# A change to a kernel

A Trainium2 kernel in raw Bass. Each change is traced through the code before it is run; then its result is given, and at the end why.

## The inputs

From the reference program:

~~~python
D_MODEL = 2048
BATCH = 1
SEQ = 256
DEPTH = 2
GRID_W = 64
CTX_LEN = 256
N_MIXERS = 2
N_RET_LAYERS = (DEPTH + 1) // 2
N_ATTN_LAYERS = DEPTH // 2
RET_HEADS = 8
RET_DK = D_MODEL // RET_HEADS
RET_DV = 2 * RET_DK
RET_CHUNK = 128
RET_QK_W = RET_HEADS * RET_DK
RET_V_W = RET_HEADS * RET_DV
RET_IN = 2 * RET_QK_W + 2 * RET_V_W
ATTN_HEADS = 16
ATTN_KV_HEADS = 4
ATTN_HEAD_DIM = D_MODEL // ATTN_HEADS
ATTN_GROUP = ATTN_HEADS // ATTN_KV_HEADS
WINDOW = 128
ATTN_BLOCK = 128
ATTN_Q_W = ATTN_HEADS * ATTN_HEAD_DIM
ATTN_KV_W = ATTN_KV_HEADS * ATTN_HEAD_DIM
ATTN_IN = 2 * ATTN_Q_W + 2 * ATTN_KV_W
ROPE_BASE = 10000.0
EPS = 1e-6
NEG_INF = -1e30
DEPTH_2 = 1
MEM_LEN = 256
HEAD_DIM = 128
MOBA_HEADS = 8
MOBA_BLOCK = 256
MOBA_TOPK = 3
MOBA_Q_CHUNK = 16
DIL_CONFIGS = ((128, 1), (512, 4), (2048, 16))
DIL_HEADS_PER_GROUP = 4
MEM_HEADS = 4
MEM_HEAD_DIM = 256
ROPE_THETA = 10000.0
RMS_EPS = 1e-6
NEG = -1e30
N_BRANCH = 3
W_A = MOBA_HEADS * HEAD_DIM
def setup_inputs(seed=0):
    out = dict(first_inputs(seed))
    for name, value in second_inputs(seed + 1).items():
        if name != "x":
            out[name + "_2"] = value
    return out
def setup_inputs(seed=0):
    import zlib
    import numpy as np
    out = dict(_drawn_inputs(seed))
    spreads = {}
    factors = {'ada_b': 5.337,
     'ret_norm_gain': 2.804,
     'attn_q_gain': 8.0,
     'attn_k_gain': 8.0,
     'attn_sink': 8.0,
     'norm_in_g_2': 6.421,
     'norm_mem_g_2': 8.0}
    for name, (base, spread) in spreads.items():
        noise = np.random.default_rng([zlib.crc32(name.encode()), seed]).standard_normal(out[name].shape)
        drawn = base * np.exp(spread * noise) if base else spread * noise
        out[name] = __import__('jax').numpy.asarray(drawn.astype(out[name].dtype))
    for name, factor in factors.items():
        out[name] = (out[name] * factor).astype(out[name].dtype)
    return out
~~~

## The kernel

This version passes the check below. Parts that the changes do not touch are left out, as marked.

~~~python
from contextlib import ExitStack
import numpy as np
import concourse.bass as bass
from concourse import mybir
F32, F32R, BF16 = mybir.dt.float32, mybir.dt.float32r, mybir.dt.bfloat16
ALU, ACT = mybir.AluOpType, mybir.ActivationFunctionType
AX = mybir.AxisListType
P = 128
D_MODEL = 2048
KT = D_MODEL // P
L = 256
T = 2 * L
DEPTH = 2
RET_HEADS, RET_DK, RET_DV = 8, 256, 512
RET_Q, RET_V = RET_HEADS * RET_DK, RET_HEADS * RET_DV
ATTN_HEADS, ATTN_KV, HEAD = 16, 4, 128
# ... lines 17 to 34 left out
BANKS = 8
SLOTS = 4
# ... lines 37 to 39 left out
def columns(sizes):
    at, out = 0, {}
    for name, n in sizes:
        out[name] = (at, n)
        at += n
    return out, at
PARAMS, PARAMS_N = columns([
    ("gain0", KT), ("gain1", KT), ("ada_b0", MOD_TILES), ("ada_b1", MOD_TILES), ("ret_gain", RET_V // P),
# ... lines 48 to 54 stand in the diff
    p = np.arange(P)
    t = np.arange(L)
    tables = np.zeros((P, TABLES_N), f32)
    def put(name, value):
        at, n = TABLES[name]
# ... lines 60 to 67 stand in the diff
        ang = pos.astype(f32) * inv[:, None]
        sign = np.where(p % (2 * half) < half, -1.0, 1.0).astype(f32)[:, None]
        return np.cos(ang).astype(f32), (np.sin(ang) * sign).astype(f32)
    row, col = np.broadcast_to(t // GRID_W, (P, L)), np.broadcast_to(t % GRID_W, (P, L))
    cr, sr = rope(row, 64)
    cc, sc = rope(col, 64)
    rope0 = np.concatenate([cr, cc, sr, sc], 1)
    rope1 = np.concatenate(rope(np.where(p[:, None] < HEAD // 2, row, col), 32), 1)
    rope2 = np.concatenate(rope(np.broadcast_to(t, (P, L)), 64), 1)
    i = p[:, None] + P * np.arange(2)[None, :]
    delta = i[:, :, None] - t[None, None, :]
    mask1 = np.zeros((P, 2, T), f32)
    mask1[:, :, :L] = np.where(np.abs(delta) <= WINDOW, 0.0, NEG)
    causal = np.where(delta >= 0, 0.0, NEG)
    dilated = [np.where((delta >= 0) & (delta <= w) & (delta % d == 0), 0.0, NEG) for w, d in DIL]
# ... lines 83 to 89 stand in the diff
        for k in range(0, k_tiles, 8):
            out.append((what, name, 0, k, 8, n0, P))
    def ada(layer, n):
        for k in range(0, KT, 4):
            out.append((("ada", layer, n), "ada_w", layer, k, 4, n * 2 * P, 2 * P))
    def values(what, name, n0, c):
        out.append((what, name, 0, 2 * c, 2, n0, 512))
# ... lines 97 to 144 left out
        for name, part in (("mo_k", 1), ("mo_q", 0), ("mo_z", 3)):
# ... lines 146 to 148 left out
        for name, part in (("di_k", 1), ("di_q", 0), ("di_v", 2)):
# ... lines 150 to 154 left out
        for name, part in (("me_q", 0), ("me_z", 1)):
# ... lines 156 to 158 left out
    for pair in range(KT // 2):
# ... lines 160 to 163 left out
        for j in range(2):
            tile(("pa", pair, j), "w_proj_a_2", n0 + j * P, 8)
            tile(("ga", pair, j), "w_in_2", at_g + n0 + j * P)
            tile(("pm", pair, j), "w_proj_m_2", n0 + j * P, 8)
            tile(("gm", pair, j), "w_in_2", at_g + 2 * D_MODEL + n0 + j * P)
# ... lines 169 to 171 left out
STREAM = stream_order()
CHUNKS = len(STREAM)
# ... lines 174 to 179 stand in the diff
    def up(self, *what, by=1):
        self.n += by
        self.values[what] = self.n
        return self.sem, by
    def at(self, *what):
        return self.sem, self.known.get(what, 1)
# ... lines 186 to 203 left out
    def up(self, *what):
        return self.sems[self.of(*what)], 1
    def at(self, *what):
        b, n = self.known.get(what, (0, 1))
        return self.sems[b], n
# ... lines 209 to 216 left out
class Signals:
    def __init__(self, nc, ctx, known):
        def sem(name):
            return ctx.enter_context(nc.semaphore(f"s_{name}"))
        self.hi, self.lo, self.mm = sem("hi"), sem("lo"), sem("mm")
        self.raw = [sem(f"raw{i}") for i in range(SLOTS)]
        self.load = {name: sem(f"load_{name}") for name in LOADS}
        self.banks = Banks([sem(f"emptied{b}") for b in range(BANKS)], known.get("banks", {}))
# ... lines 225 to 229 left out
class Memory:
    def __init__(self, nc, ctx):
        def sb(name, shape, dt=F32):
            return ctx.enter_context(nc.sbuf_tensor(name, shape, dt))
        self.psum = [ctx.enter_context(nc.psum_tensor(f"bank{b}", [P, 512], F32)) for b in range(BANKS)]
        self.raw = [sb(f"raw{s}", [P, CHUNK]) for s in range(SLOTS)]
        self.w_hi = [sb(f"w_hi{s}", [P, CHUNK], F32R) for s in range(SLOTS)]
        self.w_lo = [sb(f"w_lo{s}", [P, CHUNK], F32R) for s in range(SLOTS)]
        self.res = sb("res", [P, KT, T])
        self.h_hi = sb("h_hi", [P, KT, T], F32R)
        self.h_lo = sb("h_lo", [P, KT, T], F32R)
        self.rstd = sb("rstd", [P, T])
        self.ones_mean = sb("ones_mean", [P, P])
        self.eps = sb("eps", [P, 1])
        self.par = sb("par", [P, PARAMS_N])
        self.tab = sb("tab", [P, TABLES_N])
        self.sq = [sb(f"sq{i}", [P, T]) for i in range(2)]
        self.sq_sum = sb("sq_sum", [P, T])
        self.mod = [sb(f"mod{i}", [P, MOD_TILES, 2]) for i in range(DEPTH)]
# ... lines 249 to 258 stand in the diff
            def place(name, shape, dt=F32):
                offset = at[0]
                size = int(np.prod(shape[1:])) * (2 if dt == BF16 else 4)
# ... lines 262 to 264 left out
        sb = stage()
        self.qk = sb("qk", [P, 4, T])
        self.vg = sb("vg", [P, 8, T])
        self.decay = sb("decay", [P, 2, T])
        self.s_ctx = sb("s_ctx", [P, 2, T])
        self.s_lat = sb("s_lat", [P, 2, L])
        self.o_hi = sb("o_hi", [P, 4, T], F32R)
        self.o_lo = sb("o_lo", [P, 4, T], F32R)
        self.tmp = [sb(f"tmp{i}", [P, L]) for i in range(2)]
        self.o_rstd = sb("o_rstd", [P, T])
# ... lines 275 to 282 stand in the diff
        self.mem_k = self.qk[:, :, :].rearrange("p a (b c) -> p (a b) c", c=L)
# ... lines 284 to 286 left out
        sb = stage()
        self.a_q = sb("a_q", [P, GROUP, L])
        self.a_k = sb("a_k", [P, ATTN_KV, T])
        self.a_v_all = sb("a_v_all", [P, 4, ATTN_KV * HEAD])
        self.a_v = sb("a_v", [P, 4, P])
        self.nsq = [sb(f"a_sq{i}", [P, T]) for i in range(2)]
        self.nrstd = [sb(f"a_rstd{i}", [P, T]) for i in range(2)]
# ... lines 294 to 296 left out
        self.a_pt = sb("a_pt", [P, 4, L])
# ... lines 298 to 304 stand in the diff
        self.h_t1 = [self.a_s[i // 2][:, i % 2, :] for i in range(4)]
        sb = stage()
# ... lines 307 to 311 left out
        self.mask2 = sb("b_mask", [P, MASK2_N], BF16)
# ... lines 313 to 328 left out
        at, size = PARAMS[name]
        return self.par[:, at + k:at + k + n] if n else self.par[:, at:at + size]
    def table(self, name):
        at, size = TABLES[name]
        return self.tab[:, at:at + size]
def flat(x):
    return x.rearrange("p a b -> p (a b)")
def diff(m, mt, shift):
    at = TABLES["diff"][0] + DIFF0 - P * mt + shift
    return m.tab[:, at:at + L]
def sync_program(nc, m, s, d):
    sp = nc.sync
# ... lines 341 to 348 stand in the diff
        sp.dma_start(d["out"][:, k:k + 4, :], m.res[:, k:k + 4, LAT]).then_inc(s.load["out"], 16)
    sp.wait_ge(s.load["out"], 16 * KT // 4)
def tensor_program(nc, m, s):
    pe = nc.tensor
    banks = s.banks
    ident, ones_parts = m.table("ident"), m.table("sum_parts")
    def bank(*what):
        b = banks.take(*what)
        if banks.times[b] > 1:
# ... lines 358 to 365 stand in the diff
        pe.matmul(out, sh, ml, start=False, stop=False)
        return pe.matmul(out, sl, mh, start=False, stop=stop)
    def tile(what, cols, k_tiles=KT, k0=0, acts=None):
        xh, xl = acts or (m.h_hi, m.h_lo)
        out = bank(*what)[:, 0:cols.stop - cols.start]
        for first in range(0, k_tiles, 8):
            wh, wl = weights(FIRST[what] + first // 8)
            for k in range(first, first + 8):
                w = slice((k - first) * P, (k - first + 1) * P)
                mm = product(out, (wh[:, w], wl[:, w]), (xh[:, k0 + k, cols], xl[:, k0 + k, cols]),
                             k == 0, k == k_tiles - 1)
            mm.then_inc(s.mm, 1)
    def pair(what, c, cols, acts, k0=0):
        xh, xl = acts
        outs = [bank(*what, j) for j in range(2)]
        wh, wl = weights(c)
        for j in range(2):
            for k in range(4):
                w = slice(k * 2 * P + j * P, k * 2 * P + (j + 1) * P)
                mm = product(outs[j][:, 0:cols.stop - cols.start], (wh[:, w], wl[:, w]),
                             (xh[:, k0 + k, cols], xl[:, k0 + k, cols]), k == 0, k == 3)
        mm.then_inc(s.mm, 1)
    def values_banks(what, tiles):
        return [bank(*what, t) for t in range(tiles)]
    def values_chunk(what, outs, c):
        wh, wl = weights(FIRST[what] + values_chunks[c] if what == ("v", 0) else FIRST[what] + c)
        for t, out in enumerate(outs):
            for k in range(2):
                kk = 2 * c + k
                a, w = slice(t * P, (t + 1) * P), slice(k * 512, (k + 1) * 512)
                mm = product(out[:, :], (m.h_hi[:, kk, a], m.h_lo[:, kk, a]), (wh[:, w], wl[:, w]), kk == 0, kk == KT - 1)
# ... lines 397 to 415 stand in the diff
        out = bank("mean", what)
        pe.wait_ge(*s["sq_sum"].at(what, KT - 1))
        pe.matmul(out[:, 0:cols.stop - cols.start], m.ones_mean[:, :], m.sq_sum[:, cols], start=True, stop=True
                  ).then_inc(*s["meaned"].up(what))
    pe.wait_ge(*s["cond_done"].at())
# ... lines 421 to 429 left out
    pe.wait_ge(*s["h_lo"].at("mem", KT - 1))
    for n in range(8):
# ... lines 432 to 436 left out
        for t in range(2):
            mm = pe.transpose(out[:, t * P:(t + 1) * P], m.tmp[0][:, t * P:(t + 1) * P], ident)
        mm.then_inc(*s["mv_turned"].up(n))
# ... lines 440 to 445 left out
    banks.held = [banks.values["v", 0, t][0] for t in range(4)]
    for c in range(8):
        pe.wait_ge(*s["h_lo"].at(0, 2 * c + 1))
# ... lines 449 to 452 left out
    banks.held = ()
    ada_turn(0, 23)
    for h in range(RET_HEADS):
# ... lines 456 to 462 left out
        for mt in range(2):
            for dt in range(2):
                mm = pe.matmul(outs[mt][:, :], m.qk[:, 2 + dt, L + mt * P:L + (mt + 1) * P], m.qk[:, dt, :],
                               start=dt == 0, stop=dt == 1)
        mm.then_inc(*s["scored"].up(h, "ctx"))
        for mt in range(2):
            for dt in range(2):
                mm = pe.matmul(outs[2][:, mt * L:(mt + 1) * L], m.qk[:, 2 + dt, mt * P:(mt + 1) * P], m.qk[:, dt, LAT],
                               start=dt == 0, stop=dt == 1)
        mm.then_inc(*s["scored"].up(h, "lat"))
# ... lines 473 to 476 left out
        for j in range(4):
# ... lines 478 to 480 left out
            for mt in range(2):
                mm = pe.matmul(out[:, LAT], m.v[:, mt, dv], m.s_lat[:, mt, :], start=False, stop=mt == 1,
                               skip_group_check=True)
            mm.then_inc(*s["o_out"].up(h, j))
# ... lines 485 to 488 left out
        pe.matmul(out[:, :], m.ones_dv[:, :], m.qk[:, 0, :], start=True, stop=True).then_inc(*s["o_meaned"].up(h))
# ... lines 490 to 514 left out
    for c in range(8):
        pe.wait_ge(*s["h_lo"].at(1, 2 * c + 1))
        values_chunk(("av",), outs, c)
    def norm(what, i):
        out = bank("norm", *what)
        pe.wait_ge(*s["squared"].at(*what))
        pe.matmul(out[:, :], m.ones_head[:, :], m.nsq[i][:, :], start=True, stop=True).then_inc(*s["n_meaned"].up(*what))
    def scores(what, queries, keys, width):
        for qt in range(2):
            qs = slice(qt * P, (qt + 1) * P)
            for a0 in range(0, width, 512):
                out = bank("s", *what, qt, a0)
                for at, n, pairs in keys:
                    if a0 <= at < a0 + 512:
                        for i, (q, k) in enumerate(pairs):
                            mm = pe.matmul(out[:, at - a0:at - a0 + n], q[:, qs], k, start=i == 0, stop=i == len(pairs) - 1)
                mm.then_inc(*s["scored"].up(*what, qt, a0))
    def transposes(what, probs, width):
        pe.wait_ge(*s["probs"].at(*what))
        for kt0 in range(0, width // P, 2):
            out = bank("pt", *what, kt0)
            for kt in range(kt0, kt0 + 2):
                for qt in range(2):
                    at = (kt - kt0) * L + qt * P
                    mm = pe.transpose(out[:, at:at + P], probs[:, qt, kt * P:(kt + 1) * P], ident)
            mm.then_inc(*s["p_turned"].up(*what, kt0))
    def outputs(what, values, pt, width):
        pe.wait_ge(*banks.at("pt", *what, width // P - 2))
        for n, tiles in enumerate(values):
            out = bank("pv", *what, n)
            for kt, v in enumerate(tiles):
                mm = pe.matmul(out[:, LAT], v, pt[:, kt, :], start=kt == 0, stop=kt == len(tiles) - 1)
            mm.then_inc(*s["pv"].up(*what, n))
# ... lines 548 to 558 left out
    for kv in range(ATTN_KV):
# ... lines 560 to 602 left out
    for n in range(2):
        outs = values_banks(("bv", n), 2)
        for c in range(8):
            if n == 0:
                pe.wait_ge(*s["h_lo"].at(2, 2 * c + 1))
# ... lines 608 to 629 left out
    for h in range(DIL_HEADS):
# ... lines 631 to 645 left out
        for j0, k in ((0, 2), (2, 1)):
            out = bank("di_vt", h, j0)
            for j in range(k):
                for t in range(2):
                    at = (j * 2 + t) * P
                    mm = pe.transpose(out[:, at:at + P], m.raw_v[:, j0 + j, t * P:(t + 1) * P], ident)
            mm.then_inc(*s["mv_turned"].up("di", h, j0))
# ... lines 653 to 674 left out
    for p in range(KT // 2):
# ... lines 676 to 678 left out
        for j in range(2):
            tile(("pa", p, j), LAT, 8, Y_A, (m.y_hi, m.y_lo))
            tile(("ga", p, j), LAT)
            tile(("pm", p, j), LAT, 8, Y_M, (m.y_hi, m.y_lo))
# ... lines 683 to 686 left out
    mean("x3", LAT)
def scalar_program(nc, m, s, d):
# ... lines 689 to 704 stand in the diff
        return m.psum[banks.of(*what)]
    def square(what, k, x):
# ... lines 707 to 714 left out
    def ada_part(layer, n):
        ahead(("ada", layer, n), 4)
# ... lines 717 to 723 stand in the diff
    def h_parts(layer, k, h_t):
        t = h_t[k % 4]
# ... lines 726 to 730 left out
        act.activation(m.h_hi[:, k, :], t, ACT.Copy).then_inc(*s["h_hi"].up(layer, k))
    def tanh(what, out, cols=LAT):
        ahead(what)
        done(what)
        act.activation(out, psum(*what)[:, cols], ACT.Tanh, scale=0.5).then_inc(*s["tanh"].up(*what))
    def swap(what, out, x, half, source):
        act.wait_ge(*source)
        for p0 in range(0, P, 2 * half):
            act.activation(out[p0:p0 + half], x[p0 + half:p0 + 2 * half], ACT.Copy)
            i = act.activation(out[p0 + half:p0 + 2 * half], x[p0:p0 + half], ACT.Copy)
        i.then_inc(*s["swapped"].up(*what))
    act.dma_start(m.tab[:, :], d["tables"]).then_inc(s.load["tab"], 16)
# ... lines 743 to 751 stand in the diff
    act.dma_start(m.rope0[:, :, :], d["rope0"].rearrange("p (a b) -> p a b", a=4)).then_inc(s.load["rope0"], 16)
    act.wait_ge(s.load["mem_in"], 16)
    for n in range(4):
        ada_part(0, n)
        for k in range(4 * n, 4 * n + 4):
            square("mem", k, (sq_out(k, SIDE), m.mem_raw[:, k, :]))
    act.dma_start(m.res[:, :, :], d["tokens_in"]).then_inc(s.load["tok"], 16)
    root(("mean", "mem"), s["meaned"].at("mem"), m.rstd[:, SIDE])
    for n in range(4, 8):
        ada_part(0, n)
        for k in range(4 * (n - 4), 4 * (n - 4) + 4):
            act.wait_ge(*s["h_raw"].at("mem", k))
            act.activation(m.h_hi[:, k, SIDE], m.mem_t[k % 4], ACT.Copy).then_inc(*s["h_hi"].up("mem", k))
    act.wait_ge(s.load["tok"], 16)
    act.wait_ge(*s["meaned"].at("mem"))
    for n in range(8):
# ... lines 768 to 772 left out
        act.activation(m.mem_v[:, :, n * P:(n + 1) * P], psum("mv_t", n)[:, LAT].rearrange("p (t c) -> p t c", c=P),
                       ACT.Copy).then_inc(*banks.up("mv_t", n))
# ... lines 775 to 785 left out
    for c in range(8):
        if c < 7:
            h_parts(0, 2 * c + 2, m.h_t0)
            h_parts(0, 2 * c + 3, m.h_t0)
# ... lines 790 to 796 stand in the diff
    act.wait_ge(s.load["kv_out"], 32)
    act.wait_ge(s.mm, FIRST["v", 0] + 32)
    values(("v", 0), 4, m.v)
    for h in range(RET_HEADS):
        last = h == RET_HEADS - 1
        fwd, bwd = h, h + RET_HEADS
# ... lines 803 to 813 left out
        for j in range(4):
            act.wait_ge(*s["o_out"].at(h, j))
            act.activation(m.qk[:, j, :], psum("o", h, j)[:, :], ACT.Square).then_inc(*s["o_squared"].up(h, j))
# ... lines 817 to 819 left out
        for j in range(4):
            act.wait_ge(*s["o_normed"].at(h, j))
            act.activation(m.o_hi[:, j, :], m.g[:, j, :], ACT.Copy).then_inc(*s["o_hi"].up(h, j))
            if last and j < 3:
                ada_part(1, 16 + j)
        if not last:
            what = ("v", h + 1)
            ahead(what, 8)
# ... lines 828 to 834 stand in the diff
                    act.wait_ge(*banks.at("ret_out", h, n, j))
# ... lines 836 to 840 left out
    act.wait_ge(*s["added"].at("ret", RET_HEADS - 1))
    act.dma_start(m.rope1[:, :, :], d["rope1"].rearrange("p (a b) -> p a b", a=2)).then_inc(s.load["attn_tables"], 16)
    act.dma_start(m.mask1[:, :, :], d["mask1"].rearrange("p (a b) -> p a b", a=2)).then_inc(s.load["attn_tables"], 16)
# ... lines 844 to 848 left out
    for c in range(8):
# ... lines 850 to 856 stand in the diff
        act.wait_ge(*source)
# ... lines 858 to 880 left out
    def y_high(what, n, out, g, key):
        act.wait_ge(*banks.at("pv", *what, n))
        act.activation(out, g, ACT.Copy).then_inc(*s["y_hi"].up(*key))
# ... lines 884 to 899 left out
    for kv in range(ATTN_KV):
# ... lines 901 to 903 left out
        act.activation(m.a_v[:, :, :], m.a_v_all[:, :, kv * HEAD:(kv + 1) * HEAD], ACT.Copy).then_inc(*s["v_set"].up("a", kv))
# ... lines 905 to 943 left out
        q_squares(1)
# ... lines 945 to 951 stand in the diff
                    act.wait_ge(*banks.at("attn_out", kv, n, j))
# ... lines 953 to 956 left out
    act.dma_start(m.mask2[:, :], d["mask2"]).then_inc(s.load["block_tables"], 16)
    def h2_parts(c):
        for k in (2 * c, 2 * c + 1):
            act.wait_ge(*s["h_raw"].at(2, k))
            act.activation(m.h_hi[:, k, LAT], m.h_t2[k % 6], ACT.Copy).then_inc(*s["h_hi"].up(2, k))
    h2_parts(0)
    h2_parts(1)
    for n in range(2):
# ... lines 965 to 971 stand in the diff
        transposes(("mo", h), m.b_pt, L)
# ... lines 973 to 982 left out
    for h in range(MOBA_HEADS):
# ... lines 984 to 992 left out
        act.wait_ge(*banks.at("bv", 1, 1))
        act.activation(m.b_v[:, 0, :, :], m.b_v_all[:, :, h * HEAD:(h + 1) * HEAD], ACT.Copy).then_inc(*s["v_set"].up("mo", h))
# ... lines 995 to 1055 left out
    def gate(p, name, j, before):
        if before:
            act.wait_ge(*s["merged"].at(*before))
        ahead((name, p, j))
        done((name, p, j))
# ... lines 1061 to 1073 stand in the diff
    for n in range(KT):
        ahead(("wo", n))
# ... lines 1076 to 1078 left out
def vector_program(nc, m, s):
    dve = nc.vector
# ... lines 1081 to 1096 stand in the diff
        return m.psum[banks.of(*what)]
    def add_square(what, k, cols):
# ... lines 1099 to 1114 left out
    def modulation(layer, n):
        dve.wait_ge(*banks.at("ada_t", layer, n))
        for j in range(2):
            dve.tensor_copy(m.mod_shift[j][:, :], m.mod[layer][:, 0:KT, j])
            i = dve.scalar_tensor_tensor(out=m.mod_scale[j][:, :], in0=m.mod[layer][:, KT:2 * KT, j], scalar=1.0,
                                         in1=m.param(f"gain{layer}"), op0=ALU.add, op1=ALU.mult)
        i.then_inc(*s["mod_scale"].up(layer))
    def modulation_gate(layer):
        dve.wait_ge(*banks.at("ada_t", layer, 23))
        for j in range(2):
            i = dve.tensor_copy(m.mod_gate[j][:, :], m.mod[layer][:, 2 * KT:3 * KT, j])
        i.then_inc(*s["mod_gate"].up(layer))
    def h_raws(layer, c, h_t):
        for k in (2 * c, 2 * c + 1):
            dve.tensor_tensor(h_t[k % 4], m.res[:, k, :], m.rstd[:, :], ALU.mult).then_inc(*s["h_raw"].up(layer, k))
    def h_lows(layer, c, h_t):
        for k in (2 * c, 2 * c + 1):
            dve.wait_ge(*s["h_hi"].at(layer, k))
            dve.tensor_tensor(m.h_lo[:, k, :], h_t[k % 4], m.h_hi[:, k, :].bitcast(F32), ALU.subtract
                              ).then_inc(*s["h_lo"].up(layer, k))
    def rotate(what, x, swapped, cos, sin, own):
        dve.wait_ge(*own)
        dve.wait_ge(*s["swapped"].at(*what))
        dve.tensor_tensor(x, x, cos, ALU.mult)
        dve.tensor_tensor(swapped, swapped, sin, ALU.mult).then_inc(*step.up())
        dve.wait_ge(*step.now())
        dve.tensor_tensor(x, x, swapped, ALU.add).then_inc(*s["roped"].up(*what))
    def silu(what, g, cols=LAT):
        ahead(what)
        dve.wait_ge(*s["tanh"].at(*what))
# ... lines 1145 to 1161 stand in the diff
    dve.wait_ge(*step.now())
    dve.tensor_tensor(lt[0], lt[0], logit, ALU.min).then_inc(*step.up("logit"))
    dve.wait_ge(*s["cond_act"].at("logit"))
    dve.tensor_scalar(lt[0], lt[1], 2.0, None, ALU.add).then_inc(*step.up())
# ... lines 1166 to 1168 left out
    dve.tensor_tensor(lt[0], lt[0], lt[1], ALU.mult).then_inc(*step.up())
    dve.wait_ge(*step.now())
    dve.tensor_tensor(lt[2], lt[0], lt[0], ALU.mult).then_inc(*step.up())
    dve.wait_ge(*step.now())
    dve.tensor_scalar(lt[3], lt[2], 1.0 / (2 * LOG1P_TERMS - 1), None, ALU.mult).then_inc(*step.up())
# ... lines 1174 to 1178 left out
    dve.tensor_scalar(lt[3], lt[3], 1.0, -2.0, ALU.add, op1=ALU.mult).then_inc(*step.up())
    dve.wait_ge(*step.now())
    dve.tensor_tensor(lt[3], lt[3], lt[0], ALU.mult).then_inc(*step.up())
    dve.wait_ge(*step.now())
    dve.scalar_tensor_tensor(out=m.lg[:, :], in0=logit, scalar=0.0, in1=lt[3], op0=ALU.min, op1=ALU.add
                             ).then_inc(*step.up())
# ... lines 1185 to 1192 stand in the diff
        ahead(("ada", 0, n), 4)
        ada_add(0, n)
        for k in range(4 * n, 4 * n + 4):
            add_square("mem", k, SIDE)
    reciprocal(("mean", "mem"), m.rstd[:, SIDE], ("mem",))
    dve.wait_ge(*s["rstd"].at("mem"))
    for n in range(4, 8):
        ahead(("ada", 0, n), 4)
        ada_add(0, n)
        ks = range(4 * (n - 4), 4 * (n - 4) + 4)
        for k in ks:
            dve.scalar_tensor_tensor(out=m.mem_t[k % 4], in0=m.mem_raw[:, k, :], scalar=m.param("mem_gain", k, 1),
                                     in1=m.rstd[:, SIDE], op0=ALU.mult, op1=ALU.mult).then_inc(*s["h_raw"].up("mem", k))
        for k in ks:
            dve.wait_ge(*s["h_hi"].at("mem", k))
            dve.tensor_tensor(m.h_lo[:, k, SIDE], m.mem_t[k % 4], m.h_hi[:, k, SIDE].bitcast(F32), ALU.subtract
                              ).then_inc(*s["h_lo"].up("mem", k))
    for n in range(8):
        ahead(("mk", n))
        done(("mk", n))
        dve.tensor_copy(m.mem_k[:, n, :], psum("mk", n)[:, LAT]).then_inc(*banks.up("mk", n))
# ... lines 1214 to 1216 left out
        dve.tensor_copy(m.tmp[0][:, :], psum("mv", n)[:, LAT]).then_inc(*banks.up("mv", n))
# ... lines 1218 to 1228 left out
    for c in range(8):
        if c < 7:
            h_raws(0, c + 1, m.h_t0)
            h_lows(0, c + 1, m.h_t0)
        if c < 6:
# ... lines 1234 to 1240 stand in the diff
    dve.wait_ge(s.load["rope0"], 16)
    dve.wait_ge(*s["mod_gate"].at(0))
    def add_out(what, tile, sides, stage):
        for side in sides:
            cols = (LAT, SIDE)[side]
            i = dve.scalar_tensor_tensor(out=m.res[:, tile, cols], in0=psum(*what)[:, cols],
# ... lines 1247 to 1249 left out
    for h in range(RET_HEADS):
# ... lines 1251 to 1260 left out
        for mt in range(2):
            dve.wait_ge(*s["roped"].at(h, 2 + mt))
            dve.tensor_scalar(m.tmp[mt][:, :], diff(m, mt, 0), m.nlg[:, bwd:bwd + 1], None, ALU.mult).then_inc(*step.up())
            dve.wait_ge(*step.now())
            dve.scalar_tensor_tensor(out=m.decay[:, mt, SIDE], in0=diff(m, mt, 0), scalar=m.lg[:, fwd:fwd + 1],
                                     in1=m.tmp[mt][:, :], op0=ALU.mult, op1=ALU.min).then_inc(*s["decay_arg"].up(h, mt))
# ... lines 1267 to 1278 left out
        dve.tensor_tensor(m.s_lat[:, :, :], psum("s", h, 2)[:, :].rearrange("p (a b) -> p a b", a=2),
                          m.decay[:, :, SIDE], ALU.mult).then_inc(*banks.up("s", h, 2))
# ... lines 1281 to 1283 left out
        for j in range(4):
            dve.wait_ge(*s["o_squared"].at(h, j))
            dve.scalar_tensor_tensor(out=m.g[:, j, :], in0=psum("o", h, j)[:, :],
                                     scalar=m.half_gain[:, 4 * h + j:4 * h + j + 1], in1=m.g[:, j, :],
                                     op0=ALU.mult, op1=ALU.mult).then_inc(*banks.up("o", h, j))
        dve.tensor_tensor(m.qk[:, 0:4:2, :], m.qk[:, 0:4:2, :], m.qk[:, 1:4:2, :], ALU.add).then_inc(*step.up())
        dve.wait_ge(*step.now())
        dve.tensor_tensor(m.qk[:, 0, :], m.qk[:, 0, :], m.qk[:, 2, :], ALU.add).then_inc(*s["o_summed"].up(h))
# ... lines 1292 to 1298 left out
        for j in range(4):
            dve.tensor_tensor(m.g[:, j, :], m.g[:, j, :], m.o_rstd[:, :], ALU.mult).then_inc(*s["o_normed"].up(h, j))
            dve.wait_ge(*s["o_hi"].at(h, j))
            dve.tensor_tensor(m.o_lo[:, j, :], m.g[:, j, :], m.o_hi[:, j, :].bitcast(F32), ALU.subtract
# ... lines 1303 to 1305 left out
                ada_add(1, 16 + j)
# ... lines 1307 to 1313 stand in the diff
            if last:
# ... lines 1315 to 1321 left out
    ada_add(1, 20)
# ... lines 1323 to 1329 stand in the diff
    h_lows(1, 0, m.h_t1)
# ... lines 1331 to 1335 left out
    for c in range(8):
# ... lines 1337 to 1343 stand in the diff
    def tile_in(what, x, cols=LAT):
        ahead(what)
        done(what)
        dve.tensor_copy(x, psum(*what)[:, 0:cols.stop - cols.start]).then_inc(*banks.up(*what))
# ... lines 1348 to 1361 left out
    def softmax(what, x, width, numbers, mask, sink):
# ... lines 1363 to 1379 left out
        dve.tensor_scalar(neg, top, -1.0, None, ALU.mult).then_inc(*s["shifted"].up(*what))
        dve.wait_ge(*s["exped"].at(*what))
        if sink is not None:
            dve.tensor_tensor(total, total, es, ALU.add).then_inc(*step.up())
# ... lines 1384 to 1389 left out
    def gated(what, n, g, gate_of, out_hi, out_lo, key, low):
# ... lines 1391 to 1395 left out
        dve.tensor_tensor(out_lo, g, out_hi.bitcast(F32), ALU.subtract).then_inc(*s[low].up(*key))
# ... lines 1397 to 1407 left out
    for kv in range(ATTN_KV):
# ... lines 1409 to 1439 left out
        pv(3)
# ... lines 1441 to 1447 stand in the diff
            if last:
# ... lines 1449 to 1452 left out
    def h2_parts(c):
        for k in (2 * c, 2 * c + 1):
            dve.scalar_tensor_tensor(out=m.h_t2[k % 6], in0=m.res[:, k, LAT], scalar=m.param("in_gain", k, 1),
                                     in1=m.rstd[:, LAT], op0=ALU.mult, op1=ALU.mult).then_inc(*s["h_raw"].up(2, k))
        for k in (2 * c, 2 * c + 1):
            dve.wait_ge(*s["h_hi"].at(2, k))
            dve.tensor_tensor(m.h_lo[:, k, LAT], m.h_t2[k % 6], m.h_hi[:, k, LAT].bitcast(F32), ALU.subtract
                              ).then_inc(*s["h_lo"].up(2, k))
    h2_parts(0)
    h2_parts(1)
    for n in range(2):
# ... lines 1464 to 1470 stand in the diff
    rope3 = [m.rope2[:, n, :].unsqueeze(1).broadcast_to([P, 3, L]) for n in range(2)]
    def scaled_in(what, x, scale):
        ahead(what)
        done(what)
        dve.tensor_scalar(x, psum(*what)[:, LAT], scale, None, ALU.mult).then_inc(*banks.up(*what))
# ... lines 1476 to 1518 left out
    def gate(p, name, j, of, first, before):
        z, what, key = m.sig[j], (name, p, j), (p, name, j)
        ahead(what)
        dve.wait_ge(*banks.at(*what))
        dve.scalar_tensor_tensor(out=z, in0=z, scalar=1.0, in1=psum(*of)[:, LAT], op0=ALU.add, op1=ALU.mult
                                 ).then_inc(*banks.up(*of))
        dve.wait_ge(*banks.at(*of))
        if first:
            dve.tensor_scalar(m.merged[j], z, 0.5, None, ALU.mult).then_inc(*s["merged"].up(*key))
        else:
            dve.wait_ge(*s["merged"].at(*before))
# ... lines 1530 to 1542 stand in the diff
            dve.tensor_tensor(m.h_lo[:, k, SIDE], m.merged[j], m.h_hi[:, k, SIDE].bitcast(F32), ALU.subtract
                              ).then_inc(*s["m_lo"].up(k))
    for n in range(KT):
        ahead(("wo", n))
        done(("wo", n))
        dve.tensor_tensor(m.res[:, n, LAT], psum("wo", n)[:, LAT], m.res[:, n, LAT], ALU.add).then_inc(*banks.up("wo", n))
# ... lines 1549 to 1551 left out
    for k in range(KT):
        dve.scalar_tensor_tensor(out=m.res[:, k, LAT], in0=m.res[:, k, LAT], scalar=m.param("final_gain", k, 1),
                                 in1=m.rstd[:, LAT], op0=ALU.mult, op1=ALU.mult).then_inc(*s["final"].up(k))
# ... lines 1555 to 1568 left out
    for c, (_, name, layer, k0, nk, n0, nn) in enumerate(STREAM):
# ... lines 1570 to 1601 left out
~~~

## The check

Each version is built for the chip and then run in the instruction-level simulator with its race detector on. The run must end, and the outputs must be finite and agree with the reference within bounds. A version can fail by a data race, a semaphore race, a deadlock, NaN or inf, wrong values, a read of memory that it has not written, or a refusal by the build. The simulator fills memory that was never written with NaN and refuses most reads of bytes that still belong to an earlier tile.

## Change 1, to the kernel above

~~~diff
--- before.py
+++ after.py
@@ -48,7 +48,7 @@
     ("q_gain", 1), ("k_gain", 1), ("sink", ATTN_HEADS), ("logit", 2 * RET_HEADS), ("cond", 2 * KT),
     ("in_gain", KT), ("mem_gain", KT), ("final_gain", KT)])
 DIFF0 = 384
-TABLES, TABLES_N = columns([("diff", 896), ("ident", P), ("ones", P), ("sum_parts", 2)])
+TABLES, TABLES_N = columns([("diff", 896), ("ident", P), ("sum_parts", 2)])
 MASK2_N = 2 * L + 2 * N_DIL * L
 def shape_constants():
     f32 = np.float32
@@ -60,8 +60,7 @@
         tables[:, at:at + n] = value
     put("diff", np.arange(896)[None, :] - DIFF0 - p[:, None])
     put("ident", np.eye(P))
-    put("ones", 1.0)
-    put("sum_parts", np.stack([(p % 2 == 0) & (p < 4), (p % 2 == 1) & (p < 4)], 1))
+    put("sum_parts", np.stack([p % 32 == 0, p % 32 == 1], 1))
     def rope(pos, half):
         n2 = f32(half)
         inv = f32(ROPE_BASE) ** (-(p % half).astype(f32) / n2)
@@ -83,7 +82,7 @@
     mask2 = np.concatenate([causal.reshape(P, -1), np.stack(dilated, 2).reshape(P, -1)], 1)
     c = np.ascontiguousarray
     return {"tables": tables, "rope0": c(rope0, f32), "rope1": c(rope1, f32), "rope2": c(rope2, f32),
-            "mask1": c(mask1.reshape(P, -1)), "mask2": c(mask2.astype(mybir.dt.np(BF16)))}
+            "mask1": c(mask1.reshape(P, -1).astype(mybir.dt.np(BF16))), "mask2": c(mask2.astype(mybir.dt.np(BF16)))}
 def stream_order():
     out = []
     def tile(what, name, n0, k_tiles=KT):
@@ -174,6 +173,11 @@
 FIRST = {}
 for _c, _b in enumerate(STREAM):
     FIRST.setdefault(_b[0], _c)
+RAW_USE = [b[0][0] == "ada" for b in STREAM]
+SPLIT = [c for c in range(CHUNKS) if not RAW_USE[c]]
+Q = [0]
+for _raw in RAW_USE:
+    Q.append(Q[-1] + (not _raw))
 class Signal:
     def __init__(self, sem, known):
         self.sem, self.known, self.n, self.values = sem, known, 0, {}
@@ -249,10 +253,8 @@
         self.mod_scale = [sb(f"mod_scale{j}", [P, KT]) for j in range(2)]
         self.mod_shift = [sb(f"mod_shift{j}", [P, KT]) for j in range(2)]
         self.mod_gate = [sb(f"mod_gate{j}", [P, KT]) for j in range(2)]
-        self.lg = sb("lg", [P, 2 * RET_HEADS])
-        self.nlg = sb("nlg", [P, 2 * RET_HEADS])
-        self.cond_parts = sb("cond_parts", [P, KT, 4], F32R)
-        self.part = [sb(f"part{i}", [4, L]) for i in range(2)]
+        self.cond = sb("cond", [P, KT, 32])
+        self.part = [sb(f"part{i}", [P, L]) for i in range(2)]
         base = nc.sbuf_base
         def stage():
             at = [base]
@@ -275,8 +277,9 @@
         self.rope0 = sb("r_rope", [P, 4, L])
         self.ones_dv = sb("ones_dv", [P, P])
         self.half_gain = sb("half_gain", [P, RET_V // P])
+        self.lg = sb("lg", [P, 2 * RET_HEADS])
+        self.nlg = sb("nlg", [P, 2 * RET_HEADS])
         self.cond_t = sb("cond_t", [P, KT, 2])
-        self.cond = sb("cond", [P, KT, 2])
         self.lt = [sb(f"lt{i}", [P, 2 * RET_HEADS]) for i in range(4)]
         self.v, self.g = self.vg[:, 0:4, :], self.vg[:, 4:8, :]
         self.mem_raw = self.vg[:, :, :].rearrange("p a (b c) -> p (a b) c", c=L)
@@ -298,7 +301,7 @@
         self.a_s = [sb(f"a_s{i}", [P, 2, T]) for i in range(2)]
         self.a_numbers = [sb(f"a_numbers{i}", [P, 10]) for i in range(2)]
         self.rope1 = sb("a_rope", [P, 2, L])
-        self.mask1 = sb("a_mask", [P, 2, T])
+        self.mask1 = sb("a_mask", [P, 2, T], BF16)
         self.ones_head = sb("a_ones", [P, P])
         self.gains = sb("a_gains", [P, 2])
         self.sinks = sb("a_sinks", [P, GROUP])
@@ -341,8 +344,10 @@
     sp.dma_start(m.par[:, :], d["params"]).then_inc(s.load["par"], 16)
     for c in range(CHUNKS):
         slot = c % SLOTS
-        if c >= SLOTS:
-            sp.wait_ge(s.lo, c - SLOTS + 1)
+        if c >= SLOTS and RAW_USE[c - SLOTS]:
+            sp.wait_ge(s.mm, c - SLOTS + 1)
+        elif c >= SLOTS:
+            sp.wait_ge(s.lo, Q[c - SLOTS] + 1)
         sp.dma_start(m.raw[slot][:, :], d["stream"][c]).then_inc(s.raw[slot], 16)
     for k in range(0, KT, 4):
         sp.wait_ge(*s["final"].at(k + 3))
@@ -358,8 +363,8 @@
             pe.wait_ge(*banks.free(b))
         return m.psum[b]
     def weights(c):
-        pe.wait_ge(s.lo, c + 1)
-        return m.w_hi[c % SLOTS], m.w_lo[c % SLOTS]
+        pe.wait_ge(s.lo, Q[c] + 1)
+        return m.w_hi[Q[c] % SLOTS], m.w_lo[Q[c] % SLOTS]
     def product(out, stat, moving, start, stop):
         (sh, sl), (mh, ml) = stat, moving
         pe.matmul(out, sh, mh, start=start, stop=False)
@@ -397,19 +402,19 @@
         mm.then_inc(s.mm, 1)
     values_chunks = [c + 4 * min(c, 6) for c in range(8)]
     def ada(layer, n):
-        out = bank("ada", layer, n)[0:4, 0:L]
+        out = bank("ada", layer, n)[:, 0:L]
         for c in range(4):
-            wh, wl = weights(FIRST["ada", layer, n] + c)
-            for k in range(4):
-                kk, w = 4 * c + k, slice(k * L, (k + 1) * L)
-                pe.matmul(out, m.cond_parts[:, kk, :], wh[:, w], start=kk == 0, stop=False)
-                mm = pe.matmul(out, m.cond_parts[:, kk, :], wl[:, w], start=False, stop=kk == KT - 1)
+            chunk = FIRST["ada", layer, n] + c
+            pe.wait_ge(s.raw[chunk % SLOTS], 16 * (chunk // SLOTS + 1))
+            for j in range(4):
+                mm = pe.matmul(out[32 * j:32 * j + 32, :], m.cond[:, 4 * c + j, :],
+                               m.raw[chunk % SLOTS][:, j * L:(j + 1) * L], start=c == 0, stop=c == 3)
             mm.then_inc(s.mm, 1)
     def ada_turn(layer, n):
         out = bank("ada_t", layer, n)
         pe.wait_ge(*banks.at("ada", layer, n))
         for j in range(2):
-            mm = pe.matmul(out[:, 2 * j:2 * j + 2], m.part[n % 2][0:4, j * P:(j + 1) * P], ones_parts[0:4, :],
+            mm = pe.matmul(out[:, 2 * j:2 * j + 2], m.part[n % 2][:, j * P:(j + 1) * P], ones_parts,
                            start=True, stop=True)
         mm.then_inc(*s["ada_turned"].up(layer, n))
     def mean(what, cols):
@@ -689,16 +694,16 @@
     act = nc.scalar
     banks = s.banks
     split = [0]
-    def weights_before(c):
-        while split[0] < min(c, CHUNKS):
-            n = split[0]
+    def weights_to(c):
+        while split[0] < min(Q[c] + SLOTS, len(SPLIT)):
+            n, raw = split[0], SPLIT[split[0]]
             split[0] += 1
-            act.wait_ge(s.raw[n % SLOTS], 16 * (n // SLOTS + 1))
+            act.wait_ge(s.raw[raw % SLOTS], 16 * (raw // SLOTS + 1))
             if n >= SLOTS:
-                act.wait_ge(s.mm, n - SLOTS + 1)
-            act.activation(m.w_hi[n % SLOTS][:, :], m.raw[n % SLOTS][:, :], ACT.Copy).then_inc(s.hi, 1)
+                act.wait_ge(s.mm, SPLIT[n - SLOTS] + 1)
+            act.activation(m.w_hi[n % SLOTS][:, :], m.raw[raw % SLOTS][:, :], ACT.Copy).then_inc(s.hi, 1)
     def ahead(what, n=2):
-        weights_before(FIRST[what] + n - 1 + SLOTS)
+        weights_to(FIRST[what] + n - 1)
     def done(what, n=2):
         act.wait_ge(s.mm, FIRST[what] + n)
     def psum(*what):
@@ -717,7 +722,7 @@
         done(("ada", layer, n), 4)
         if n >= 2:
             act.wait_ge(*s["ada_turned"].at(layer, n - 2))
-        act.activation(m.part[n % 2][:, :], psum("ada", layer, n)[0:4, 0:L], ACT.Copy).then_inc(*banks.up("ada", layer, n))
+        act.activation(m.part[n % 2][:, :], psum("ada", layer, n)[:, 0:L], ACT.Copy).then_inc(*banks.up("ada", layer, n))
     def root(what, meaned, out):
         act.wait_ge(*meaned)
         act.activation(out, psum(*what)[:, 0:out.shape[1]], ACT.Sqrt, bias=m.eps[:, 0:1]).then_inc(*banks.up(*what))
@@ -743,9 +748,7 @@
     act.wait_ge(s.load["par"], 16)
     act.activation(m.cond_t[:, :, :], m.param("cond").rearrange("p (k b) -> p k b", b=2), ACT.Tanh, scale=0.5
                    ).then_inc(*s["cond_act"].up("tanh"))
-    act.wait_ge(*s["dve_step"].at("cond"))
-    act.activation(m.cond_parts[:, :, 0:2], m.cond[:, :, :], ACT.Copy).then_inc(*s["cond_act"].up("hi"))
-    weights_before(SLOTS)
+    weights_to(0)
     act.dma_start(m.mem_raw, d["mem_in"]).then_inc(s.load["mem_in"], 16)
     act.wait_ge(*s["dve_step"].at("logit"))
     act.activation(m.lt[1][:, :], m.lt[0][:, :], ACT.Exp).then_inc(*s["cond_act"].up("logit"))
@@ -790,7 +793,7 @@
         if c < 6:
             ada_part(0, 18 + c)
         else:
-            weights_before(FIRST["v", 0] + c + 24 + SLOTS)
+            weights_to(FIRST["v", 0] + c + 24)
     def values(what, tiles, v, cols=slice(0, 512)):
         for t in range(tiles):
             act.activation(v[:, t, cols], psum(*what, t)[:, :], ACT.Copy).then_inc(*banks.up(*what, t))
@@ -828,7 +831,7 @@
             act.wait_ge(s.mm, FIRST[what] + 8)
             values(what, 4, m.v)
         for n in range(KT // 2):
-            weights_before(FIRST["ret_out", h] + n + SLOTS)
+            weights_to(FIRST["ret_out", h] + n)
             if last:
                 for j in range(2):
                     k = 2 * n + j
@@ -850,7 +853,7 @@
         if c < 7:
             h_parts(1, 2 * c + 2, m.h_t1)
             h_parts(1, 2 * c + 3, m.h_t1)
-        weights_before(FIRST["av",] + c + SLOTS)
+        weights_to(FIRST["av",] + c)
     act.wait_ge(s.mm, FIRST["av",] + 8)
     values(("av",), 4, m.a_v_all)
     def norm_squares(what, i, x, source):
@@ -945,7 +948,7 @@
         pv(3)
         q_norm(1)
         for n in range(KT // 2):
-            weights_before(FIRST["attn_out", kv] + n + SLOTS)
+            weights_to(FIRST["attn_out", kv] + n)
             if last:
                 for j in range(2):
                     k = 2 * n + j
@@ -965,7 +968,7 @@
         for c in range(8):
             if n == 0 and c + 2 < 8:
                 h2_parts(c + 2)
-            weights_before(FIRST["bv", n] + c + SLOTS)
+            weights_to(FIRST["bv", n] + c)
         act.wait_ge(s.mm, FIRST["bv", n] + 8)
         values(("bv", n), 2, m.b_v_all, slice(512 * n, 512 * n + 512))
     def moba_back(h):
@@ -1061,13 +1064,13 @@
         act.activation(m.sig[j], psum(name, p, j)[:, LAT], ACT.Tanh, scale=0.5).then_inc(*banks.up(name, p, j))
     act.wait_ge(*s["y_lo"].at("me", MEM_HEADS - 1, 1))
     for p in range(KT // 2):
-        weights_before(FIRST["pb", p] + SLOTS)
+        weights_to(FIRST["pb", p])
         for j in range(2):
             gate(p, "gb", j, (p - 1, "gm", j) if p else None)
         for j in range(2):
-            weights_before(FIRST["pa", p, j] + SLOTS)
+            weights_to(FIRST["pa", p, j])
             gate(p, "ga", j, (p, "gb", j))
-            weights_before(FIRST["pm", p, j] + SLOTS)
+            weights_to(FIRST["pm", p, j])
             gate(p, "gm", j, (p, "ga", j))
             act.wait_ge(*s["merged"].at(p, "gm", j))
             act.activation(m.h_hi[:, 2 * p + j, SIDE], m.merged[j], ACT.Copy).then_inc(*s["m_hi"].up(2 * p + j))
@@ -1081,16 +1084,16 @@
     banks = s.banks
     step = s["dve_step"]
     split = [0]
-    def weights_before(c):
-        while split[0] < min(c, CHUNKS):
-            n = split[0]
+    def weights_to(c):
+        while split[0] < min(Q[c] + SLOTS, len(SPLIT)):
+            n, raw = split[0], SPLIT[split[0]]
             split[0] += 1
             dve.wait_ge(s.hi, n + 1)
             slot = n % SLOTS
-            dve.tensor_tensor(m.w_lo[slot][:, :], m.raw[slot][:, :], m.w_hi[slot][:, :].bitcast(F32), ALU.subtract
+            dve.tensor_tensor(m.w_lo[slot][:, :], m.raw[raw % SLOTS][:, :], m.w_hi[slot][:, :].bitcast(F32), ALU.subtract
                               ).then_inc(s.lo, 1)
     def ahead(what, n=2):
-        weights_before(FIRST[what] + n - 1 + SLOTS)
+        weights_to(FIRST[what] + n - 1)
     def done(what, n=2):
         dve.wait_ge(s.mm, FIRST[what] + n)
     def psum(*what):
@@ -1145,17 +1148,16 @@
         dve.scalar_tensor_tensor(out=g, in0=g, scalar=1.0, in1=psum(*what)[:, cols], op0=ALU.add, op1=ALU.mult
                                  ).then_inc(*banks.up(*what))
     dve.memset(m.eps[:, :], EPS).then_inc(*step.up("eps"))
+    dve.memset(m.cond[:, :, :], 0.0).then_inc(*step.up("zero"))
     cond_in = m.param("cond").rearrange("p (k b) -> p k b", b=2)
     dve.wait_ge(s.load["par"], 16)
+    dve.wait_ge(*step.at("zero"))
     dve.wait_ge(*s["cond_act"].at("tanh"))
-    dve.scalar_tensor_tensor(out=m.cond[:, :, :], in0=m.cond_t[:, :, :], scalar=1.0, in1=cond_in, op0=ALU.add,
+    dve.scalar_tensor_tensor(out=m.cond_t[:, :, :], in0=m.cond_t[:, :, :], scalar=1.0, in1=cond_in, op0=ALU.add,
                              op1=ALU.mult).then_inc(*step.up())
     dve.wait_ge(*step.now())
-    dve.tensor_scalar(m.cond[:, :, :], m.cond[:, :, :], 0.5, None, ALU.mult).then_inc(*step.up("cond"))
-    dve.wait_ge(*s["cond_act"].at("hi"))
-    dve.tensor_tensor(m.cond_parts[:, :, 2:4], m.cond[:, :, :], m.cond_parts[:, :, 0:2].bitcast(F32), ALU.subtract
-                      ).then_inc(*s["cond_done"].up())
-    weights_before(SLOTS)
+    dve.tensor_scalar(m.cond[:, :, 0:2], m.cond_t[:, :, :], 0.5, None, ALU.mult).then_inc(*s["cond_done"].up())
+    weights_to(0)
     logit = m.param("logit")
     lt = [x[:, :] for x in m.lt]
     dve.tensor_scalar(lt[0], logit, -1.0, None, ALU.mult).then_inc(*step.up())
@@ -1185,8 +1187,8 @@
     dve.wait_ge(*step.now())
     dve.tensor_scalar(m.nlg[:, :], m.lg[:, :], -1.0, None, ALU.mult).then_inc(*step.up("nlg"))
     dve.wait_ge(s.load["tab"], 16)
-    dve.tensor_scalar(m.ones_mean[:, :], m.table("ones"), 1.0 / D_MODEL, None, ALU.mult)
-    dve.tensor_scalar(m.ones_dv[:, :], m.table("ones"), 1.0 / RET_DV, None, ALU.mult)
+    dve.memset(m.ones_mean[:, :], 1.0 / D_MODEL)
+    dve.memset(m.ones_dv[:, :], 1.0 / RET_DV)
     dve.tensor_scalar(m.half_gain[:, :], m.param("ret_gain"), 0.5, None, ALU.mult).then_inc(*s["tables_set"].up())
     dve.wait_ge(s.load["mem_in"], 16)
     for n in range(4):
@@ -1234,7 +1236,7 @@
             ahead(("ada", 0, 18 + c), 4)
             ada_add(0, 17 + c)
         else:
-            weights_before(FIRST["v", 0] + c + 24 + SLOTS)
+            weights_to(FIRST["v", 0] + c + 24)
     ada_add(0, 23)
     modulation_gate(0)
     dve.wait_ge(s.load["kv_out"], 32)
@@ -1307,7 +1309,7 @@
         if not last:
             ahead(("v", h + 1), 8)
         for n in range(KT // 2):
-            weights_before(FIRST["ret_out", h] + n + SLOTS)
+            weights_to(FIRST["ret_out", h] + n)
             dve.wait_ge(s.mm, FIRST["ret_out", h] + n + 1)
             for j in range(2):
                 add_out(("ret_out", h, n, j), 2 * n + j, (0, 1), "ret")
@@ -1323,7 +1325,7 @@
     ada_add(1, 21)
     modulation(1, 15)
     dve.wait_ge(*s["rstd"].at("x1"))
-    dve.tensor_scalar(m.ones_head[:, :], m.table("ones"), 1.0 / HEAD, None, ALU.mult).then_inc(*s["added"].up("ret", RET_HEADS - 1))
+    dve.memset(m.ones_head[:, :], 1.0 / HEAD).then_inc(*s["added"].up("ret", RET_HEADS - 1))
     dve.tensor_scalar(m.gains[:, 0:1], m.param("q_gain"), HEAD ** -0.5, None, ALU.mult)
     dve.tensor_copy(m.gains[:, 1:2], m.param("k_gain")).then_inc(*step.up("gains"))
     h_raws(1, 0, m.h_t1)
@@ -1337,7 +1339,7 @@
         if c < 7:
             h_raws(1, c + 1, m.h_t1)
             h_lows(1, c + 1, m.h_t1)
-        weights_before(FIRST["av",] + c + SLOTS)
+        weights_to(FIRST["av",] + c)
     dve.wait_ge(s.load["attn_tables"], 32)
     dve.wait_ge(*step.at("gains"))
     dve.wait_ge(*s["mod_gate"].at(1))
@@ -1441,7 +1443,7 @@
         if not last:
             q_norm(kv + 1, 1)
         for n in range(KT // 2):
-            weights_before(FIRST["attn_out", kv] + n + SLOTS)
+            weights_to(FIRST["attn_out", kv] + n)
             dve.wait_ge(s.mm, FIRST["attn_out", kv] + n + 1)
             for j in range(2):
                 add_out(("attn_out", kv, n, j), 2 * n + j, (0,), "attn")
@@ -1464,7 +1466,7 @@
         for c in range(8):
             if n == 0 and c + 2 < 8:
                 h2_parts(c + 2)
-            weights_before(FIRST["bv", n] + c + SLOTS)
+            weights_to(FIRST["bv", n] + c)
     dve.wait_ge(s.load["block_tables"], 32)
     causal = m.mask2[:, 0:2 * L].rearrange("p (a b) -> p a b", a=2)
     dilated = m.mask2[:, 2 * L:].rearrange("p (a b) -> p a b", a=2)
@@ -1530,13 +1532,13 @@
             dve.scalar_tensor_tensor(out=m.merged[j], in0=z, scalar=0.5, in1=m.merged[j], op0=ALU.mult, op1=ALU.add
                                      ).then_inc(*s["merged"].up(*key))
     for p in range(KT // 2):
-        weights_before(FIRST["pb", p] + SLOTS)
+        weights_to(FIRST["pb", p])
         for j in range(2):
             gate(p, "gb", j, ("pb", p, j), True, None)
         for j in range(2):
-            weights_before(FIRST["pa", p, j] + SLOTS)
+            weights_to(FIRST["pa", p, j])
             gate(p, "ga", j, ("pa", p, j), False, (p, "gb", j))
-            weights_before(FIRST["pm", p, j] + SLOTS)
+            weights_to(FIRST["pm", p, j])
             gate(p, "gm", j, ("pm", p, j), False, (p, "ga", j))
             k = 2 * p + j
             dve.wait_ge(*s["m_hi"].at(k))
~~~

### Trace

1. Hunks in order.
- Tables: "ones" goes, and `sum_parts` becomes `p % 32 == 0` / `== 1`.
- `mask1` becomes BF16 in the host data and in SBUF.
- New `RAW_USE`, `SPLIT` and `Q` give raw/split indices for stream chunks.
- Memory: `cond` becomes [P, KT, 32], `part` becomes [P, L], `cond_parts` goes, and `lg`/`nlg` move into the retention stage.
- SP: the raw-slot reuse wait is `s.mm` for ada chunks and `s.lo` with `Q` for the others.
- PE: `weights` indexes by `Q[c]`. `ada` reads raw fp32 into four 32-partition strips. `ada_turn` contracts over 128 partitions.
- ACT and DVE: `weights_before` becomes `weights_to` at every call. `part` copies cover 128 partitions. The "cond" and "hi" handshakes go.
- DVE: `cond` is zeroed, then columns 0:2 are filled. Three constant matrices come from memset.

2. Is the new `ada` product legal and right? Chunk c holds four k tiles of 256 columns, 1024 in all. For j = 0..3 the stationary operand is `m.cond[:, 4*c+j, :]` (128 x 32), and the output is partitions 32j..32j+31, columns 0:256 of one bank. `start=c == 0` fires four times in one bank, once per quadrant. The Trainium skill's PSUM page limits a zero region to the bank times the quadrants written, so strip 1's start does not clear strip 0. At c = 3 each strip has summed k = j, 4+j, 8+j, 12+j. Start partitions 0/32/64/96 are legal column tiles. The strips share row tiles, so the collision between different row tiles does not arise.

3. Does the turn recover the sum? `part` now receives 128 partitions. Rows 32j and 32j+1 carry the two filled columns, and the other rows come from zero columns of `cond`. `ones_parts` picks p % 32 = 0 and 1, so the four strips add up. All 128 rows are written by strips j = 0..3 before `banks.at("ada", ...)` lets the turn read the copy. The numbers agree.

4. Who writes `cond`? The memset raises "zero", and DVE waits on `step.at("zero")`. The first op rewrites `cond_t` elementwise in place after ACT's tanh signal. After `step.now()` the second op writes `cond[:, :, 0:2]` and raises `cond_done`, which PE awaits. The only printed waiter on "cond" and "hi" left with their producers. No read of unwritten bytes arises here.

5. Constants. `ones_mean`, `ones_dv` and `ones_head` are fp32 tiles, filled by memset with the same values. The `half_gain` and "added" signals follow as before. `mask1` is fed like `mask2`, already BF16. How `d["mask1"]` is declared is left out, so nothing is concluded from it. `lg` and `nlg` have printed uses only in the setup and in the retention loop, which is their new stage.

6. SP's waits. For c = 4 with chunk 0 an ada chunk, the wait is mm >= 1. For chunk c the general ada case is mm >= c-3, meaning chunk c-4 has been multiplied. For a split predecessor the wait is lo >= Q[c-4]+1, exactly its own w_lo. Each raw slot has one DMA in flight, so no partial increments mix. The safety of the slots holds; what remains is whether progress does.

7. `weights_to(0)` on ACT: `while split[0] < min(Q[c] + SLOTS, len(SPLIT))` with `Q[0]` = 0 gives four trips, n = 0..3, over `raw = SPLIT[0..3]`. The old call `weights_before(SLOTS)` waited for chunks 0..3. Which chunk is SPLIT[0]? The earliest split chunks are multiplied against h tiles, `h_hi[:, k, SIDE]` from "mem". ACT writes these only in its loop for n = 4..7, after `ada_part(0, n)`, whose `done(("ada", layer, n), 4)` needs mm past ada(0, 4). Since mm counts chunks in stream order, ada(0, 0..4) are 20 chunks ahead of any split chunk. So SPLIT[0] >= 20. PE waits `s["h_lo"].at("mem", KT - 1)` before its mk/mv loop, which points to all eight ada groups coming first, hence 32.

8. What does ACT then wait for? With SPLIT[0] = 32 it is `act.wait_ge(s.raw[0], 16*(8+1))` = 144. SP issues chunk 32 only after mm >= 29. With the weaker bound of 20, SP needs mm >= 17. Either way PE must get beyond ada(0, 3), the sixteenth chunk, while ACT stands at this wait. ACT has not yet issued the `mem_in` DMA, nor run `ada_part(0, 0)`, which follows in program order.

9. Could PE run all eight ada groups into eight banks without ACT? Lines 421 to 429, which hold the PE order, are left out, but the passing version fixes the needed part. There `ada_part(0, 2)` called `weights_before(FIRST + 3 + 4)`, with FIRST = 8, so chunks below 15 were split. It then waited on `s["ada_turned"].at(0, 0)`. Chunk 15, the last of ada(0, 3), could be split only after that wait. Old `weights(15)` needed `s.lo` >= 16, so if PE had placed ada_turn(0, 0) after ada(0, 3), the passing version would have hung. Hence PE issues `ada_turn(0, 0)` before the end of ada(0, 3), when mm is at most 15.

10. `ada_turn(0, 0)` begins with `pe.wait_ge(*banks.at("ada", 0, 0))`. That increment comes from ACT's copy into `part[0]`, after `weights_to(0)`. The circle is ACT on raw chunk SPLIT[0], SP on mm >= 17 at least (29 for chunk 32), PE on ACT's bank release. DVE offers no way out: after `cond_done` it also enters `weights_to(0)` and stands at `s.hi` >= 1, which ACT never raises.

11. Does the stream buffering loosen this? Four raw slots allow SP to run at most to chunk mm+3. With mm <= 15 that is chunk 18, still short of 20. Nothing else raises `s.mm`, so the bound is firm.

12. Similar places. Later calls look four split chunks ahead, across any ada groups interleaved at `ada(0, 18+c)` or `ada(1, 16+j)`, and could repeat the pattern; they are never reached. The arithmetic, the PSUM regions and the zero fill looked sound in steps 2 to 6, so no earlier numeric or memory fault competes. The circle depends on no timing: every schedule should halt shortly after start with ACT, DVE, PE and SP all waiting. The forecast is a deadlock.

Verdict before the run: it deadlocks (chance of passing: 4 in 100).

### Result

The version deadlocked.

~~~text
DeadlockException: Deadlock detected!
simulate(): machine quiescent with 20 timeline(s) still parked — deadlock:
  core 0 I-111: parked on SemWait { wait: SyncWait { sync_type: semaphore, id: 102, ant_name: Some("s_mm"), wait_mode: sem_ge_imm, wait_value: Some(5), wait_reg: None }, receive_overhead_ns: 0 }
  core 0 I-1997: parked on SemWait { wait: SyncWait { sync_type: semaphore, id: 129, ant_name: Some("s_tables_set"), wait_mode: sem_ge_imm, wait_value: Some(1), wait_reg: None }, receive_overhead_ns: 12 }
  core 0 I-23286: parked on SemWait { wait: SyncWait { sync_type: semaphore, id: 103, ant_name: Some("s_raw0"), wait_mode: sem_ge_imm, wait_value: Some(144), wait_reg: None }, receive_overhead_ns: 8 }
  core 0 I-27373: parked on SemWait { wait: SyncWait { sync_type: semaphore, id: 100, ant_name: Some("s_hi"), wait_mode: sem_ge_imm, wait_value: Some(1), wait_reg: None }, receive_overhead_ns: 7 }
[cut]
~~~

## Trying a fix

Steps 7 and 8 found it: `weights_to(0)` holds ACT at `s_raw0` >= 144, chunk 32, and DVE at `s_hi` >= 1. PE sticks earlier than step 10 says, at `s_tables_set`, which DVE raises later; SP needs `s_mm` >= 5. The lookahead must count stream chunks. The list is cut.

~~~diff
--- before.py
+++ after.py
@@ -696,5 +696,5 @@
     split = [0]
     def weights_to(c):
-        while split[0] < min(Q[c] + SLOTS, len(SPLIT)):
+        while split[0] < Q[min(c + SLOTS, CHUNKS)]:
             n, raw = split[0], SPLIT[split[0]]
             split[0] += 1
@@ -1086,5 +1086,5 @@
     split = [0]
     def weights_to(c):
-        while split[0] < min(Q[c] + SLOTS, len(SPLIT)):
+        while split[0] < Q[min(c + SLOTS, CHUNKS)]:
             n, raw = split[0], SPLIT[split[0]]
             split[0] += 1
~~~

`Q[min(c + SLOTS, CHUNKS)]` counts split chunks up to c+3, the old horizon. Their raw and split slots need `s.mm` at most c, as before, so later interleaved groups are covered too; `weights_to(0)` makes no trips. `Q[CHUNKS]` exists and equals `len(SPLIT)`. The remaining risk is what the early halt hid: the four-strip accumulation, the moved `lg` and `nlg`, and the new attention-stage offsets. Steps 2 to 5 hold, which favours a pass. Chance of passing: 85 in 100.

The patched version failed with a data race.

~~~text
RaceCondition: Single-core race (core 0)
WRITE(s_ctx_52) without proper synchronization with prior op READ(s_ctx_52) which is DVE instruction #57, but this WRITE is only synchronized with DVE instructions through #56.
Prior Instruction I-27481 : DVE TensorTensor wait:S[s_h_hi]>=1 out=[dt.float32r@h_lo_set+256:[[8192, 128], [1, 256]]] in=[dt.float32@s_ctx_52_set:[[1024, 128], [1, 256]], dt.float32@h_hi_set+256:[[8192, 128], [1, 256]]] op=AluOpType.subtract  update:S[s_h_lo]++1
[cut]
~~~

### A second try, on top of the first

The deadlock is gone; a race it hid shows. The message is cut before the writer's name. The prior read, I-27481 (DVE #57), is the `h_lo` subtraction for "mem" k = 0: it waits `s_h_hi` >= 1 and writes `h_lo` at +256. Its fp32 input lies in `s_ctx`, so `m.mem_t` likely aliases that tensor. The likely writer is the n = 5 product for k = 4, into `m.mem_t[0]` again. Waiting for `h_hi` of k = 3 proves only the four products done, through #56. Formerly the turn that `ada_add` likely waits on stood behind PE's `s.lo` wait, which covered later DVE work; the change's PE wait on `s.raw` removed that link. DVE needs its own wait for k - 1 before each later group. `h_raws` tiles are covered by the intervening pair's handshake.

~~~diff
--- before.py
+++ after.py
@@ -1203,4 +1203,6 @@
         ada_add(0, n)
         ks = range(4 * (n - 4), 4 * (n - 4) + 4)
+        if n > 4:
+            dve.wait_ge(*s["h_lo"].at("mem", ks[0] - 1))
         for k in ks:
             dve.scalar_tensor_tensor(out=m.mem_t[k % 4], in0=m.mem_raw[:, k, :], scalar=m.param("mem_gain", k, 1),
~~~

For n = 5, 6, 7 the wait is `h_lo` >= 4, 8, 12, exactly the increments already issued by DVE, so it cannot deadlock and leaves no uncounted increment. It orders all four reads before the tiles are rewritten. The risk is another reuse that leaned on the removed `s.lo` link inside left-out lines, or a later layout or numeric fault; the printed loops after this one carry their own handshakes. Chance of passing: 77 in 100.

The patched version passed the check.

The pass confirms both patches together: the look-ahead again counts stream chunks, and DVE waits for its last `h_lo` before it rewrites the `mem_t` tiles; nothing ran on a chip. Together they cure both faults. They give up looking four split chunks ahead across whole ada groups, and let no "mem" group start its products before the previous one's subtractions finish. The writer in the race was inferred, since the message is cut before its name. The alias of `mem_t`, what `ada_add` waits on, and the cover for the `h_raws` tiles rest on left-out lines. PE as the waiter on `s_tables_set` was likewise inferred.

## Why change 1 failed

The rule for the look-ahead comes from the code: an in-order program must not wait for a chunk whose delivery needs its own later work. Raw chunk c + 3 needs nothing beyond the first c chunks. The old bound, `min(c, CHUNKS)` with `SLOTS` added by the caller, counted stream chunks and so kept within that.

The second fault has its own rule: the check wants a rewrite of a tile on the same engine to be ordered after the tile's last reader by a semaphore wait or an explicit drain. The last `h_raw` of a group comes before that group's `h_lo` subtractions, so ACT's `h_hi` cannot order them. In the passing version the order likely came through the ada turn: PE's `s.lo` wait for the next ada chunks covered DVE splits issued after those subtractions. Reading ada chunks raw removed it, and a wait on `h_lo` states the order directly.

A chip would hang on the first fault too. The hangs page of the Trainium skill names unsatisfiable semaphore waits as a cause of hangs, and these waits are in the program.

The trace in hindsight. The forecast of a deadlock was right. Steps 7 and 8 decided it: four forced trips at `weights_to(0)`, then a wait for 144, which the message prints.

Step 10 is false in where it places two of the waits: "PE on ACT's bank release" and "SP on mm >= 17 at least". The message has `s_tables_set` >= 1, with mm at 4, so PE likely stopped before it reached `ada_turn(0, 0)`. SP's parked wait is mm >= 5, for chunk 8; 29 is what chunk 32 would need.

Steps 7 and 9 inferred PE's order around left-out lines. The result settles `SPLIT[0]` as 32.

Step 12's "no earlier numeric or memory fault competes" holds for order of meeting. However, the trace never examined reuse of the `mem_t` tiles once the ada splits were gone. The first try's run showed a race there, and the patched version passed with a wait on `h_lo`. The `h_t` tiles of `h_raws` passed without a wait of their own.

To carry over. When a look-ahead is recounted over a filtered subset of a stream, evaluate its calls with real indices, the first one included: check that each raw chunk a call waits for can be delivered without any work that follows the call in the same engine's program. Also list the orderings that the dropped items' waits used to supply.
